# A change to a kernel

A Trainium2 kernel in Tile. Each change is traced through the code before it is run; then its result is given, and at the end why.

## The inputs

From the reference program:

~~~python
D_MODEL = 1024
BATCH = 1
SEQ = 512
DEPTH = 1
N_ATTN_HEADS = 8
SUB_HEAD_DIM = 64
V_HEAD_DIM = 2 * SUB_HEAD_DIM
ATTN_WIDTH = N_ATTN_HEADS * V_HEAD_DIM
ROPE_THETA = 10000.0
Q_BLOCK = 128
LAMBDA_BASE = 0.8
LAMBDA_AMP = 0.6
LAMBDA_RATE = 0.3
LRU_WIDTH = 1024
LRU_BLOCKS = 8
LRU_BLOCK_DIM = LRU_WIDTH // LRU_BLOCKS
CONV_WIDTH = 4
CONV_PAD_LEFT = (CONV_WIDTH - 1) // 2
CONV_PAD_RIGHT = CONV_WIDTH - 1 - CONV_PAD_LEFT
LRU_C = 8.0
N_DIRECTIONS = 2
N_GATED_BRANCHES = 2
PROJ_WIDTH = 3 * ATTN_WIDTH + 2 * LRU_WIDTH + N_GATED_BRANCHES * D_MODEL
SPLIT_POINTS = (ATTN_WIDTH, 2 * ATTN_WIDTH, 3 * ATTN_WIDTH,
                3 * ATTN_WIDTH + LRU_WIDTH, 3 * ATTN_WIDTH + 2 * LRU_WIDTH)
N_GROUPS = 4
EXPERTS_PER_GROUP = 4
N_EXPERTS = N_GROUPS * EXPERTS_PER_GROUP
TOP_K_IN_GROUP = 2
EXPERT_HIDDEN = 512
TOKEN_BLOCK = 128
RMS_EPS = 1e-6
kernel_name = "hybrid_diffattn_rglru_hmoe_encoder"
~~~

The reference program's inputs, by name, type and shape:

~~~text
x: float32 [1, 512, 1024]
norm1_gain: float32 [1, 1024]
w_in: float32 [1, 1024, 7168]
b_gates: float32 [1, 2048]
q_norm_gain: float32 [1, 64]
k_norm_gain: float32 [1, 64]
lambda_q1: float32 [1, 64]
lambda_k1: float32 [1, 64]
lambda_q2: float32 [1, 64]
lambda_k2: float32 [1, 64]
attn_subln_gain: float32 [1, 128]
w_attn_o: float32 [1, 1024, 1024]
conv_w: float32 [1, 4, 1024]
conv_b: float32 [1, 1024]
lru_wa: float32 [1, 2, 8, 128, 128]
lru_ba: float32 [1, 2, 1024]
lru_wi: float32 [1, 2, 8, 128, 128]
lru_bi: float32 [1, 2, 1024]
lru_lambda: float32 [1, 2, 1024]
w_lru_o: float32 [1, 1024, 1024]
w_out: float32 [1, 1024, 1024]
norm2_gain: float32 [1, 1024]
w_group_router: float32 [1, 1024, 4]
b_group_router: float32 [1, 4]
w_expert_router: float32 [1, 1024, 16]
b_expert_router: float32 [1, 16]
w_expert_gate: float32 [1, 16, 1024, 512]
w_expert_up: float32 [1, 16, 1024, 512]
w_expert_down: float32 [1, 16, 512, 1024]
~~~

## The kernel

This version passes the check below. Parts that the changes do not touch are left out, as marked.

~~~python
import math
from contextlib import ExitStack
import numpy as np
import concourse.bass as bass
import concourse.tile as tile
from concourse import bass_utils, mybir
from concourse._compat import with_exitstack
F32 = mybir.dt.float32
F32R = mybir.dt.float32r
BF16 = mybir.dt.bfloat16
U32 = mybir.dt.uint32
I32 = mybir.dt.int32
AF = mybir.ActivationFunctionType
ALU = mybir.AluOpType
AX = mybir.AxisListType
P = 128
D = 1024
S = 512
KD = D // P
NT = S // P
NH = 8
EPS = 1e-6
LAM_INIT = 0.8 - 0.6 * math.exp(-0.3 * 0)
N_EXP = 16
HID = 512
CAP = 104
NR = -(-S // CAP)
RAW = 3
GATES = ((4, 7), (), (4, 7), (1, 3, 5, 7))
RAW1 = 8
HOLD = 4
SOON = 2
EARLY = 1
P0 = 2
BEHIND = 29
FIRST = 3
HEAD = 18000
VALUES = 2500
LGATES = 13500
TURN = 1500
LOGITS = 1500
ROWS = S + P
PP = {}
_o = 0
for _n, _w in (("g1", 8), ("convw", 32), ("convb", 8), ("ba", 16), ("bi", 16), ("lam", 16),
               ("bg", 16), ("sub", 1), ("g2c", 8)):
    PP[_n] = (_o, _o + _w)
    _o += _w
NPP = _o
RW = {}
_o = 0
for _n, _w in (("qg", 64), ("kg", 64), ("lq1", 64), ("lk1", 64), ("lq2", 64), ("lk2", 64), ("g2", 1024), ("rb", 20)):
    RW[_n] = (_o, _o + _w)
    _o += _w
NRW = _o
CS = {}
_o = 0
for _n, _w in (("ident", P), ("tok", NT * 4), ("slot", 1), ("nslot", 1), ("beat", 32),
               ("cos", NT * 32), ("sin", NT * 32), ("tri", P), ("iota", P)):
    CS[_n] = (_o, _o + _w)
    _o += _w
NCS = _o
NCS0, NCS1 = CS["cos"][0], CS["tri"][0]
def _constants():
    c = np.zeros((P, NCS), np.float32)
    p = np.arange(P)
    def put(n, v):
        c[:, CS[n][0]:CS[n][1]] = np.asarray(v, np.float32).reshape(P, -1)
    put("ident", np.eye(P))
    put("tri", p[:, None] < p[None, :])
    put("iota", np.broadcast_to(p[None, :] + 1, (P, P)))
    pos = np.arange(S, dtype=np.float32)
    inv = np.float32(10000.0) ** (-np.arange(0, 64, 2, dtype=np.float32) / np.float32(64))
    ang = (pos[:, None] * inv[None, :].astype(np.float32)).astype(np.float32)
    put("cos", np.cos(ang).reshape(NT, P, 32).transpose(1, 0, 2))
    put("sin", np.sin(ang).reshape(NT, P, 32).transpose(1, 0, 2))
    tok = np.zeros((P, NT, 4))
    tok[:, :, 0] = 1.0
    tok[:, :, 1] = p[:, None]
    tok[:, :, 2] = P * np.arange(NT)[None, :]
    put("tok", tok)
    put("slot", S + p)
    put("nslot", -(S + p))
    i, j = np.arange(4)[:, None], np.arange(4)[None, :]
    put("beat", np.broadcast_to(np.concatenate([j < i, j > i], 1).reshape(1, 32), (P, 32)))
    return c
def _bc(ap, axis, n):
    a = ap.unsqueeze(axis)
    shape = list(a.shape)
    shape[axis] = n
    return a.broadcast_to(shape)
@with_exitstack
def hybrid_layer(ctx, tc, x, w_in, w_ao, w_lo, w_out, w_lg, w_rt, w_eg, w_eu, w_ed, pp, rw, cst, out):
    nc = tc.nc
    PE, ACT, DVE, POOL = nc.tensor, nc.scalar, nc.vector, nc.gpsimd
    mm = PE.matmul
    def f(ap):
        return ap.bitcast(F32)
    const = ctx.enter_context(tc.tile_pool(name="const", bufs=1))
    par = ctx.enter_context(tc.tile_pool(name="par", bufs=1))
    keep = ctx.enter_context(tc.tile_pool(name="keep", bufs=1))
    wraw = ctx.enter_context(tc.tile_pool(name="wraw", bufs=RAW))
    wspl = ctx.enter_context(tc.tile_pool(name="wspl", bufs=4))
    psp = ctx.enter_context(tc.tile_pool(name="psp", bufs=1, space=bass.MemoryType.PSUM))
    dram = ctx.enter_context(tc.tile_pool(name="dscr", bufs=1, space=bass.MemoryType.DRAM))
    def pj(name):
        return psp.tile([P, 512], F32, tag="J", name=name, bufs=2)
    def pss(name):
        return psp.tile([P, 512], F32, tag="S", name=name, bufs=3)
    def pm(name, dt=F32):
        return psp.tile([P, 512], dt, tag="M", name=name, bufs=3)
    C = const.tile([P, NCS0], F32, name="cst_sb")
    nc.gpsimd.dma_start(C, cst[:, 0:NCS0])
    PPt = const.tile([P, NPP], F32, name="pp_sb")
    nc.gpsimd.dma_start(PPt, pp)
    NRW1 = RW["g2"][0]
    n1 = tc.alloc_tile_pool(name="n1", bufs=1, side="right")
    R1 = n1.tile([P, NRW1], F32, name="rw_sb")
    nc.gpsimd.dma_start(R1, rw[0:1, 0:NRW1].broadcast_to([P, NRW1]))
    T1 = n1.tile([P, NCS1 - NCS0], F32, name="cst_tab")
    nc.gpsimd.dma_start(T1, cst[:, NCS0:NCS1])
    def cs(n):
        return C[:, CS[n][0]:CS[n][1]]
    def prm(n):
        return PPt[:, PP[n][0]:PP[n][1]]
    def row(n):
        return R1[:, RW[n][0]:RW[n][1]]
    places = {"rope": (keep, 1), "u0": (keep, 1), "u1": (keep, 1), "u2": (keep, 1), "raw": (wraw, RAW)}
    def unit(tag, shape, dt, name):
        pool, n = places[tag]
        return pool.tile(shape, dt, tag=tag, name=name, bufs=n)
    ident = cs("ident")
    mhalf = const.tile([P, 32], F32, name="mhalf")
    POOL.memset(mhalf, -0.5)
    def rpow(dst, src):
        n = src.free_size()
        return POOL.tensor_tensor(dst, src, mhalf[:, :n], op=ALU.pow)
    def split(dst_hi, dst_lo, src, eng=DVE):
        ACT.copy(dst_hi, src)
        eng.tensor_tensor(dst_lo, src, f(dst_hi), op=ALU.subtract)
    def load_split(src, name, behind=()):
        hs, ls_ = [], []
        for i in range(2):
            t = wraw.tile([P, 1024], F32, tag="raw", name=f"{name}_r{i}")
            nc.sync.dma_start(t, src[:, i * 1024:(i + 1) * 1024])
            hi = wspl.tile([P, 1024], F32R, tag="whi", name=f"{name}_h{i}")
            lo = wspl.tile([P, 1024], F32R, tag="wlo", name=f"{name}_l{i}")
            with ExitStack() as order:
                for ins in behind[i:i + 1]:
                    order.enter_context(tc.issue_after(ins))
                split(hi, lo, t)
            hs += [hi[:, q * 256:(q + 1) * 256] for q in range(4)]
            ls_ += [lo[:, q * 256:(q + 1) * 256] for q in range(4)]
        return hs, ls_
    def mm3(ps, wh, wl, ah, al, first=True, last=True):
        mm(ps, wh, ah, start=first, stop=False)
        mm(ps, wh, al, start=False, stop=False)
        return mm(ps, wl, ah, start=False, stop=last)
    hmp = ctx.enter_context(tc.tile_pool(name="hm", bufs=1))
    hT = [hmp.tile([P, KD, S], F32R, tag=f"hm{i}", name=f"hT{i}") for i in range(2)]
    xs = n1.tile([P, NT, D], F32, name="xs")
    for t in range(NT):
        nc.sync.dma_start(xs[:, t], x[t * P:(t + 1) * P])
    st1 = n1.tile([P, 3, NT], F32, name="st1")
    sqj = n1.tile([P, D], F32, name="sqj")
    for t in range(NT):
# ... lines 167 to 169 left out
        if t < NT - 2:
            DVE.tensor_scalar(xs[:, t], xs[:, t], st1[:, 2, t:t + 1], None, op0=ALU.mult)
    with tc.issue_after(lms.ins):
        for t in range(NT - 2, NT):
            for c in range(2 if t == NT - 1 else 1):
# ... lines 175 to 177 left out
    for k in range(KD):
        ps = pm(f"hps{k}")
        for t in range(NT):
            PE.transpose(ps[:, t * P:(t + 1) * P], xs[:, t, k * P:(k + 1) * P], ident)
        la = ACT.activation(hT[0][:, k], ps, AF.Copy, scale=g1[:, k:k + 1])
        if k == 2:
# ... lines 184 to 186 left out
    for i_ in (la, ld, lpw):
        par_order.enter_context(tc.issue_after(i_.ins))
    hb = par.tile([P, 64], F32, name="hb")
    DVE.tensor_scalar(hb[:, 0:16], prm("ba"), 0.5, None, op0=ALU.mult)
    DVE.tensor_scalar(hb[:, 16:32], prm("bi"), 0.5, None, op0=ALU.mult)
    DVE.tensor_scalar(hb[:, 32:48], prm("bg"), 0.5, None, op0=ALU.mult)
    sp = n1.tile([P, 8, 16], F32, name="sp")
# ... lines 194 to 210 left out
    sp2 = par.tile([P, 2, 16], F32, name="sp2")
# ... lines 212 to 214 left out
    lt = n1.tile([P, 2, 64], F32, name="lt")
    ls = par.tile([P, 4], F32, name="ls")
# ... lines 217 to 222 left out
    NEGLAM = ls[:, 3:4]
    rope = unit("rope", [P, 4, NT, 64], F32, "rope")
    kg8 = n1.tile([P, 64], F32, name="kg8")
    POOL.tensor_scalar(kg8, row("kg"), 8.0, None, op0=ALU.mult)
# ... lines 227 to 237 left out
    subg = par.tile([P, 1], F32, name="subg")
# ... lines 239 to 241 left out
    held = []
    def h_(i, k):
        return hT[i][:, k]
    def go_on(last, n):
        for h in held:
            h[0] -= n
        due = [h for h in held if h[0] <= 0]
        for h in due:
            held.remove(h)
            with tc.issue_after(last.ins):
                h[1]()
    def proj_T(ps, w, cb, act):
        for k in range(KD):
            l = mm3(ps, w[0][k][:, cb * P:(cb + 1) * P], w[1][k][:, cb * P:(cb + 1) * P],
                act(0, k), act(1, k), k == 0, k == KD - 1)
            go_on(l, 3 * 512)
    def proj_N(ps, w, t, act):
        for k in range(KD):
            a, b = act[0][:, k, t * P:(t + 1) * P], act[1][:, k, t * P:(t + 1) * P]
            mm(ps, a, w[0][k], start=(k == 0), stop=False)
            mm(ps, a, w[1][k], start=False, stop=False)
            last = mm(ps, b, w[0][k], start=False, stop=(k == KD - 1))
            go_on(last, 3 * 256)
    gat = tc.alloc_tile_pool(name="gat", bufs=1)
    gT = gat.tile([P, KD, S], F32, name="gT")
    h2d = dram.tile([ROWS, D], F32, name="h2d")
    zt = gT[:, KD - 2:KD].rearrange("p k s -> p (k s)")
    with tc.issue_after(lpw.ins):
        POOL.memset(zt, 0.0)
        nc.gpsimd.dma_start(h2d[S:ROWS], zt)
        nc.gpsimd.dma_start(out[S:ROWS], zt)
    yp = tc.alloc_tile_pool(name="yl", bufs=1)
    yG = [yp.tile([P, 2, S], F32, tag=f"y{j}", name=f"yG{j}") for j in range(4)]
    yT = [[None] * 4, [None] * 4]
    lp = tc.alloc_tile_pool(name="lru", bufs=1, side="right", reuse_waits="tile")
    xpt = [lp.tile([P, S + 3], F32, name=f"xp{i}") for i in range(2)]
# ... lines 278 to 281 left out
    def gate_pieces(i, dst):
        w = []
        def piece(cb):
            if cb == 0:
                w.extend(load_split(w_in[20 + i], f"wg{i}"))
            j = 2 * i + cb
            ps = pj(f"gps{j}")
            proj_T(ps, w, cb, h_)
            ACT.activation(dst[:, j % 8], ps, AF.Tanh, bias=hb[:, 32 + j:33 + j], scale=0.5)
        return [lambda: piece(0), lambda: piece(1)]
    def gate_chunk(i, dst):
        for p_ in gate_pieces(i, dst):
            p_()
    def y_chunk(j, behind=()):
        wy = load_split(w_in[16 + j], f"wy{j}", behind)
        for cb in range(2):
            ps = pj(f"yps{j}{cb}")
            proj_T(ps, wy, cb, h_)
            ACT.copy(yG[j][:, cb], ps)
    def lru_front(j):
        wx = load_split(w_in[12 + j], f"wx{j}")
        wgr = wraw.tile([P, 1024], F32, tag="raw", name=f"wgr{j}")
        nc.sync.dma_start(wgr, w_lg[j])
        wgh = wspl.tile([P, 1024], F32R, tag="whi", name=f"wgh{j}")
        wgl = wspl.tile([P, 1024], F32R, tag="wlo", name=f"wgl{j}")
        split(wgh, wgl, wgr)
        ua = []
        tz = lp.tile([P, 4, S], F32, tag="tz", name=f"tz{j}", bufs=2)
        tu = lp.tile([P, 4, S], F32, tag="tu", name=f"tu{j}", bufs=2)
        for cb in range(2):
# ... lines 312 to 316 left out
            xr = lp.tile([P, S], F32, tag="xr", name=f"xr{c}", bufs=2)
# ... lines 318 to 320 left out
            xrh = lp.tile([P, S], F32R, tag="xrh", name=f"xrh{c}")
            xrl = lp.tile([P, S], F32R, tag="xrl", name=f"xrl{c}")
            split(xrh, xrl, xr)
            def lru_gates(cb=cb, c=c, xr=xr, xrh=xrh, xrl=xrl):
                for d in range(2):
# ... lines 326 to 332 left out
                    av = lp.tile([P, S], F32, tag=f"av{cb}{d}", name=f"av{c}_{d}", bufs=2)
# ... lines 334 to 337 left out
                    DVE.scalar_tensor_tensor(ti, ti, 1.0, xr, op0=ALU.add, op1=ALU.mult)
                    ua.append(av)
            held.append([LGATES, lru_gates])
        return ua, tz, tu
    def lru_back(j, ua, tz, tu):
        ACT.activation(tz, tz, AF.Sqrt)
        for cb in range(2):
            c = 2 * j + cb
            hs = []
            for d in range(2):
# ... lines 348 to 352 left out
                DVE.tensor_tensor_scan(ti[:, sl], av[:, sl], ti[:, sl], 0.0, op0=ALU.mult, op1=ALU.add)
                hs.append(ti)
            DVE.tensor_tensor(hs[0], hs[0], hs[1], op=ALU.add)
            DVE.scalar_tensor_tensor(hs[0], hs[0], 0.5, yG[j][:, cb], op0=ALU.mult, op1=ALU.mult)
        for i in range(2):
            if i and j < 3:
                yT[i][j] = unit(f"u{j}", [P, 2, S], F32R, f"yT{i}{j}")
            else:
                yT[i][j] = yp.tile([P, 2, S], F32R, tag=f"yl{j}" if i else f"y{j}", name=f"yT{i}{j}")
        split(yT[0][j], yT[1][j], tu[:, 0:2])
    y_chunk(0, (lsc.ins, la2.ins))
    f0 = lru_front(0)
    y_chunk(1)
# ... lines 366 to 381 left out
    late = ctx.enter_context(tc.tile_pool(name="late", bufs=1, side="right", reuse_waits="tile"))
    for tag in ("qr", "va", "vb", "q", "k0", "k1", "ee", "PT"):
        places[tag] = late, 2
    places["g2"] = late, 1
    g2r = unit("g2", [P, D], F32, "g2r")
    rbr = late.tile([P, 20], F32, name="rbr")
    wrt = late.tile([P, KD, 20], F32, name="wrt")
    at = tc.alloc_tile_pool(name="att", bufs=1, side="right", reuse_waits="tile")
    class Pair:
        pass
    def qk_half(pr, qi, tp):
        j = pr.j
        if tp == 0:
            pr.w = load_split(w_in[4 * qi + j], f"wqk{qi}{j}")
            pr.qr[qi] = unit("qr", [P, NT, 256], F32, f"qr{qi}{j}")
            pr.ss = at.tile([P, NT, 4], F32, tag="ss", name=f"ss{qi}{j}", bufs=2)
        qr, ss = pr.qr[qi], pr.ss
        ps = pj(f"qps{qi}{j}{tp}")
        for t2 in range(2):
            proj_N(ps[:, t2 * 256:(t2 + 1) * 256], pr.w, 2 * tp + t2, hT)
        tsl = slice(2 * tp, 2 * tp + 2)
        sq = at.tile([P, S], F32, tag="tmp", bufs=2, name=f"sq{qi}{j}{tp}")
# ... lines 404 to 409 left out
        t2t = at.tile([P, 2, 4, 64], F32, tag="tmp", bufs=2, name=f"t2{qi}{j}{tp}")
        rs_ = at.tile([P, 8], F32, tag="rk", bufs=2, name=f"rk{qi}{j}{tp}")
# ... lines 412 to 421 left out
    def v_half(pr, tp):
        j = pr.j
        if tp == 0:
            pr.w = load_split(w_in[8 + j], f"wv{j}")
            pr.vhl = {}
        vhl = unit("vb" if tp else "va", [P, 2, 2, 256], F32R, f"vhl{j}{tp}")
        ps = pj(f"vps{j}{tp}")
        for t2 in range(2):
            proj_N(ps[:, t2 * 256:(t2 + 1) * 256], pr.w, 2 * tp + t2, hT)
# ... lines 431 to 434 left out
    def stack(pr, hh, qi):
        j = pr.j
        ps = pm(f"tps{qi}{j}{hh}")
        for t in range(NT):
            PE.transpose(ps[:, t * P:(t + 1) * P], pr.qr[qi][:, t, hh * P:(hh + 1) * P], ident)
        names = ("q",) if qi == 0 else ("k0", "k1")
        st = [unit(n, [P, 2, S], F32R, f"st_{n}{j}{hh}") for n in names]
        for s in range(2):
            own, oth = slice(64 * s, 64 * s + 64), slice(64 - 64 * s, 128 - 64 * s)
# ... lines 444 to 452 left out
    def new_pair(j):
        pr = Pair()
        pr.j, pr.qr, pr.st, pr.s0s, pr.on = j, {}, {}, {}, {}
        return pr
    def scores(pr, hh, t):
        h = 2 * pr.j + hh
        if t == 0:
            pr.s0s[hh] = at.tile([P, NT], F32, tag="s0s", name=f"s0s{h}", bufs=2)
            pr.on[hh] = at.tile([P, NT, P], F32, tag="on", name=f"on{h}", bufs=2)
        mx = at.tile([P, 6], F32, tag="mx", name=f"mx{h}{t}", bufs=3)
        ee = unit("ee", [P, 2, S], F32, f"ee{h}{t}")
        for c in range(2):
            ps = pss(f"sps{h}{t}{c}")
            q = pr.st[hh, 0, c, 0][:, t * P:(t + 1) * P]
            mm(ps, q, pr.st[hh, 1, c, 0], start=True, stop=False)
            l = mm(ps, q, pr.st[hh, 1, c, 1], start=False, stop=True)
            go_on(l, 2 * 512)
            DVE.tensor_reduce(mx[:, c:c + 1], ps, axis=AX.X, op=ALU.max, negate=True)
            ACT.activation(ee[:, c], ps, AF.Exp, bias=mx[:, c:c + 1],
                           accum_out=(pr.s0s[hh][:, t:t + 1] if c == 0 else mx[:, 3:4]))
        return mx, ee
    def apply_v(pr, hh, t, mx, ee):
# ... lines 475 to 477 left out
        DVE.scalar_tensor_tensor(ee[:, 0], ee[:, 1], mx[:, 5:6], ee[:, 0], op0=ALU.mult, op1=ALU.add)
        pt = pm(f"pps{h}{t}")
        for kb in range(NT):
            PE.transpose(pt[:, kb * P:(kb + 1) * P], ee[:, 0, kb * P:(kb + 1) * P], ident)
        PT = unit("PT", [P, 2, S], F32R, f"PT{h}_{t}")
        split(PT[:, 0], PT[:, 1], pt)
        def outputs():
            po = pm(f"ops{h}{t}")
            for i in range(2):
                for kb in range(NT):
                    mm(po[:, 0:256], PT[:, i, kb * P:(kb + 1) * P], pr.vhl[kb // 2][:, kb % 2, hh],
                       start=(kb == 0 and i == 0), stop=(kb == NT - 1 and i == 1))
            ACT.copy(pr.on[hh][:, t], po[:, P:256])
            DVE.tensor_tensor(pr.on[hh][:, t], pr.on[hh][:, t], po[:, 0:P], op=ALU.add)
            if t == NT - 1:
                finish_head(pr, hh)
        held.append([VALUES, outputs])
    def finish_head(pr, hh):
        h = 2 * pr.j + hh
        on, s0s = pr.on[hh], pr.s0s[hh]
        so = at.tile([P, 3, NT], F32, tag="so", name=f"so{h}", bufs=2)
        sj = at.tile([P, P], BF16, tag="sj", name=f"sj{h}")
# ... lines 500 to 505 left out
        def turn():
            pt = pm(f"otp{h}")
            for t in range(NT):
                PE.transpose(pt[:, t * P:(t + 1) * P], on[:, t], ident)
            if pr.j < 3:
                ACT.activation(oT[pr.j][:, hh], pt, AF.Copy, scale=subg)
            else:
                hi, lo = new_o(h)
                ACT.activation(hi, pt, AF.Copy, scale=subg)
                DVE.scalar_tensor_tensor(lo, pt, subg, f(hi), op0=ALU.mult, op1=ALU.subtract)
        held.append([HEAD, turn])
    oS = {}
    def new_o(h):
        o = unit(("qr", "qr", "va", "vb", "q", "k0", "k1", "ee")[h], [P, 2, S], F32R, f"o{h}")
        oS[h] = o[:, 0], o[:, 1]
        return oS[h]
    def split_o(h):
        split(*new_o(h), oT[h // 2][:, h % 2])
    def pieces(pr):
        return [lambda qi=qi, tp=tp: qk_half(pr, qi, tp) for qi in range(2) for tp in range(2)] + \
               [lambda tp=tp: v_half(pr, tp) for tp in range(2)]
    def lru_out(i):
        w = load_split(w_lo[i], f"wlo{i}")
        for cb in range(2):
            j = 2 * i + cb
            ps = pj(f"lps{j}")
            proj_T(ps, w, cb, lambda i_, k: yT[i_][k // 2][:, k % 2])
            DVE.scalar_tensor_tensor(gT[:, j], gT[:, j], 1.0, ps, op0=ALU.add, op1=ALU.mult)
    nc.gpsimd.dma_start(wrt, w_rt)
    nc.gpsimd.dma_start(g2r, rw[0:1, RW["g2"][0]:RW["g2"][1]].broadcast_to([P, D]))
    nc.gpsimd.dma_start(rbr, rw[0:1, RW["rb"][0]:RW["rb"][1]].broadcast_to([P, 20]))
    DVE.scalar_tensor_tensor(wrt, wrt, math.sqrt(D), _bc(prm("g2c"), 2, 20), op0=ALU.mult, op1=ALU.mult)
    POOL.tensor_scalar(g2r, g2r, math.sqrt(D), None, op0=ALU.mult)
    pr = new_pair(0)
    pcs = pieces(pr)
    pcs[0]()
    lru_out(0)
    pcs[1]()
    lru_out(1)
    pcs[2]()
    pcs[3]()
    lru_out(2)
    stack(pr, 0, 0)
    stack(pr, 0, 1)
    pcs[4]()
    pcs[5]()
    lru_out(3)
    yp.release()
    oT = [unit(f"u{j}", [P, 2, S], F32, f"oT{j}") for j in range(3)]
    gap = tc.alloc_tile_pool(name="ga", bufs=1, reuse_waits="tile")
    gA = gap.tile([P, KD, S], F32, name="gA")
    gates = [p_ for i in range(4) for p_ in gate_pieces(i, gA)]
    for j in range(4):
        nxt = new_pair(j + 1) if j < 3 else None
        beside = [[] for _ in range(2 * NT)]
        beside[0] += [lambda: stack(pr, 1, 0)]
        beside[1] += [lambda: stack(pr, 1, 1)]
        if nxt:
            for n, p_ in zip((0, 1, 2, 3, 5, 6), pieces(nxt)):
                beside[n].append(p_)
            beside[5].append(lambda: stack(nxt, 0, 0))
            beside[6].append(lambda: stack(nxt, 0, 1))
            for n in GATES[j]:
                beside[n].append(gates.pop(0))
        else:
            for n, h in ((2, 0), (2, 1), (3, 2), (4, 3), (5, 4), (6, 5)):
                beside[n].append(lambda h=h: split_o(h))
            for n in GATES[j]:
                beside[n].append(gates.pop(0))
        steps = [(hh, t) for hh in range(2) for t in range(NT)]
        sm = {0: scores(pr, *steps[0])}
        for n, (hh, t) in enumerate(steps):
            for p_ in beside[n][:-1]:
                p_()
            if n + 1 < len(steps):
                sm[n + 1] = scores(pr, *steps[n + 1])
            apply_v(pr, hh, t, *sm.pop(n))
            for p_ in beside[n][-1:]:
                p_()
        pr = nxt
    mT = [hmp.tile([P, KD, S], F32R, tag=f"hm{i}", name=f"mT{i}") for i in range(2)]
    for i in range(4):
        w = load_split(w_ao[i], f"wao{i}")
        for cb in range(2):
            j = 2 * i + cb
            ps = pj(f"aps{j}")
            proj_T(ps, w, cb, lambda i_, k: oS[k][i_])
            DVE.scalar_tensor_tensor(gA[:, j], gA[:, j], 1.0, ps, op0=ALU.add, op1=ALU.mult)
            DVE.tensor_tensor(gA[:, j], gA[:, j], gT[:, j], op=ALU.add)
            ACT.activation(mT[0][:, j], gA[:, j], AF.Copy, scale=0.5)
            DVE.scalar_tensor_tensor(mT[1][:, j], gA[:, j], 0.5, f(mT[0][:, j]), op0=ALU.mult, op1=ALU.subtract)
    at.release()
    gap.release()
    gat.release()
    mraw1 = ctx.enter_context(tc.tile_pool(name="mraw1", bufs=1, side="right", reuse_waits="tile"))
    places["mr"] = mraw1, RAW1 - 3
    places["h2"] = mraw1, 2
    places["sq"] = mraw1, 1
    places["y2"] = mraw1, 1
    x2 = [unit(tag, [P, D], F32, f"x2_{tag}") for tag in ("u0", "u1", "u2", "rope")]
    h2 = {}
    x2Ts = unit("sq", [P, 2, 512], F32, "x2Ts")
    npost = [0]
    for t in range(NT):
        nc.gpsimd.dma_start(x2[t], x[t * P:(t + 1) * P])
    ms = ctx.enter_context(tc.tile_pool(name="ms", bufs=1, side="right", reuse_waits="tile"))
    rp = tc.alloc_tile_pool(name="router", bufs=1, side="right", reuse_waits="tile")
    st2 = rp.tile([P, 5, NT], F32, name="st2")
    rs = st2[:, 4]
    lg = rp.tile([P, NT, 5, 4], F32, name="lg")
    lg1 = rp.tile([P, NT, 20], F32, name="lg1")
    goh = rp.tile([P, NT, 4], F32, name="goh")
    cnt = rp.tile([P, NT, 5, 4], F32, name="cnt")
    o1 = rp.tile([P, NT, 16], F32, name="o1")
    sqj2 = unit("y2", [P, 512], BF16, "sqj2")
    sel = ms.tile([P, NT, 16], BF16, name="sel")
    rank = ms.tile([P, NT, 16], F32, name="rank")
    rt = ms.tile([P, 2, P], F32, name="rt")
    nc.gpsimd.dma_start(rt, cst[:, NCS1:NCS].rearrange("p (c i) -> p c i", c=2))
    tri = rp.tile([P, P], BF16, name="tri")
    DVE.tensor_copy(tri, rt[:, 0])
    ones = rp.tile([P, P], BF16, name="ones")
    DVE.memset(ones, 1.0)
    V = ms.tile([P, NT, 16, 10], BF16, name="V")
    DVE.tensor_copy(V[:, :, :, 0:4], _bc(cs("tok").rearrange("p (t c) -> p t c", t=NT), 2, 16))
    iota, slot, nslot = rt[:, 1], cs("slot"), cs("nslot")
    def post(t, part, c0, c1, then, eng=None):
        n = c1 - c0
        sq_ = ACT.activation(sqj2[:, 0:n], x2[t][:, c0:c1], AF.Square, accum_out=st2[:, part, t:t + 1])
        pt = pm(f"x2ps{t}{part}")
        for k in range(n // P):
            PE.transpose(pt[:, k * P:(k + 1) * P], x2[t][:, c0 + k * P:c0 + (k + 1) * P], ident)
        x2T = x2Ts[:, npost[0] % 2, 0:n]
        npost[0] += 1
        c_ = ACT.copy(x2T, pt[:, 0:n])
        def logits():
            pl = pss(f"lps2{t}{part}")
            for k in range(n // P):
                mm(pl[:, 0:20], x2T[:, k * P:(k + 1) * P], wrt[:, c0 // P + k], start=(k == 0), stop=(k == n // P - 1))
            return then(pl[:, 0:20])
        held.append([LOGITS, logits])
        return c_.ins
    def residual(t, ps, c0, c1):
        xsl = x2[t][:, c0:c1]
        DVE.tensor_tensor(xsl, xsl, ps, op=ALU.add)
    def scaled(eng, t, c0, c1):
        i = t // 2, c0 // 512
        if c0 % 512 == 0 and t % 2 == 0:
            h2[i] = unit("h2", [P, 2, 512], F32, f"h2_{t}{c0}")
        half = h2[i][:, t % 2]
        i_ = eng.tensor_tensor(half[:, c0 % 512:(c1 - 1) % 512 + 1], x2[t][:, c0:c1], g2r[:, c0:c1], op=ALU.mult)
        if c1 % 512 == 0:
            nc.sync.dma_start(h2d[t * P:(t + 1) * P, c1 - 512:c1], half)
        return i_.ins
    def post_a(t):
        scaled(POOL, t, 0, 512)
        post(t, 0, 0, 512, lambda pl: DVE.tensor_copy(lg1[:, t], pl))
    def post_b(t):
        scaled(POOL, t, 512, 768)
        post(t, 1, 512, 768, lambda pl: DVE.tensor_tensor(lg1[:, t], lg1[:, t], pl, op=ALU.add))
        DVE.scalar_tensor_tensor(st2[:, 3, t:t + 1], st2[:, 0, t:t + 1], D * EPS, st2[:, 1, t:t + 1],
                                 op0=ALU.add, op1=ALU.add)
    for i in range(3):
        w = load_split(w_out[i], f"wo{i}")
        for tp in range(2):
            ps = pj(f"wops{i}{tp}")
            for t2 in range(2):
                proj_N(ps[:, t2 * 256:(t2 + 1) * 256], w, 2 * tp + t2, mT)
            for t in (2 * tp, 2 * tp + 1):
                residual(t, ps[:, (t % 2) * 256:(t % 2 + 1) * 256], i * 256, (i + 1) * 256)
                if i:
                    held.append([TURN, lambda t=t, i=i: (None, post_a, post_b)[i](t)])
    beat = _bc(cs("beat").rearrange("p (i j) -> p i j", i=4), 1, 5)
    pr = pss("rank")
    def route(t):
        l_ = lg[:, t]
        bt = rp.tile([P, 5, 4, 8], F32, tag="bt", name=f"bt{t}")
        DVE.tensor_tensor(bt[:, :, :, 0:4], _bc(l_, 2, 4), _bc(l_, 3, 4), op=ALU.is_ge)
        DVE.tensor_tensor(bt[:, :, :, 4:8], _bc(l_, 2, 4), _bc(l_, 3, 4), op=ALU.is_gt)
        DVE.tensor_tensor(bt, bt, beat, op=ALU.mult)
        DVE.tensor_reduce(cnt[:, t], bt, axis=AX.X, op=ALU.add)
        DVE.tensor_scalar(goh[:, t], cnt[:, t, 0], 0.5, None, op0=ALU.is_lt)
        sel_ = DVE.scalar_tensor_tensor(sel[:, t].rearrange("p (g e) -> p g e", g=4), cnt[:, t, 1:5], 1.5, _bc(goh[:, t], 2, 4),
                                 op0=ALU.is_lt, op1=ALU.mult)
        DVE.scalar_tensor_tensor(o1[:, t].rearrange("p (g e) -> p g e", g=4), cnt[:, t, 1:5], 0.5, _bc(goh[:, t], 2, 4),
                                 op0=ALU.is_lt, op1=ALU.mult)
        block = pr[:, 16 * t:16 * (t + 1)]
        mm(block, tri, sel[:, t], start=(t == 0), stop=True)
        rank_(t)
        block = pr[:, 16 * (t + 1):16 * (t + 2)]
        for u in range(t + 1):
            mm(block, ones, sel[:, u], start=(u == 0), stop=(t == NT - 1 and u == t))
        return sel_.ins
    def rank_(t):
        DVE.scalar_tensor_tensor(rank[:, t], pr[:, 16 * t:16 * (t + 1)], 1.0, sel[:, t], op0=ALU.add, op1=ALU.mult)
    class Slots:
        def __init__(self, e, r, pool, n):
            self.e, self.r, self.pool, self.n = e, r, pool, n
            self.M = pool.tile([P, NT, CAP], BF16, tag="M", name=f"M{e}_{r}", bufs=3)
            self.ps = pm(f"slt{e}_{r}")
            self.sums = pool.tile([CAP, 4], F32, tag="svt", name=f"svt{e}_{r}", bufs=6)
            self.ix = pool.tile([CAP, 1], U32, tag="ix", name=f"ix{e}_{r}", bufs=6)
            self.wt, self.rs = self.sums[:, 1:2], self.sums[:, 2:3]
        def some(self, t0, t1):
            e, r, M, n = self.e, self.r, self.M, self.n
            rr = rank[:, t0:t1, e]
            if r:
                rr = self.pool.tile([P, NT], F32, tag="rr", name=f"rr{e}_{r}")
                DVE.tensor_scalar(rr, rank[:, :, e], float(-r * CAP), None, op0=ALU.add)
            DVE.tensor_tensor(M[:, t0:t1], _bc(iota[:, 0:CAP], 1, t1 - t0), _bc(rr, 2, CAP), op=ALU.is_equal)
            for t in range(t0, t1):
                mm(self.ps[0:CAP, 0:n], M[:, t], V[:, t, e, 0:n], start=(t == 0), stop=(t == NT - 1))
        def sum_(self, i0, i1):
            ps = self.ps[0:CAP, 1 + 3 * i0:1 + 3 * i1].rearrange("p (a b) -> p a b", b=3)
            DVE.tensor_reduce(self.sums[:, i0:i1], ps, axis=AX.X, op=ALU.add)
        def ids(self):
            sums = self.sums
            self.sum_(0, self.n // 3)
            DVE.tensor_scalar(sums[:, 3:4], self.ps[0:CAP, 0:1], nslot[0:CAP], slot[0:CAP], op0=ALU.mult, op1=ALU.add)
            return DVE.tensor_tensor(self.ix, sums[:, 3:4], sums[:, 0:1], op=ALU.add)
        def weights(self):
            self.ps = pm(f"slw{self.e}")
            for t in range(NT):
                mm(self.ps[0:CAP, 4:10], self.M[:, t], V[:, t, self.e, 4:10], start=(t == 0), stop=(t == NT - 1))
            self.sum_(1, 3)
    def post_c(t):
        rs_ = st2[:, 4, t:t + 1]
        def then(pl):
            DVE.scalar_tensor_tensor(lg[:, t].rearrange("p g e -> p (g e)"), pl, rs_, lg1[:, t], op0=ALU.mult, op1=ALU.add)
            return route(t)
        c_ = post(t, 2, 768, D, then)
        DVE.tensor_tensor(st2[:, 3, t:t + 1], st2[:, 3, t:t + 1], st2[:, 2, t:t + 1], op=ALU.add)
        rpow(rs_, st2[:, 3, t:t + 1])
        DVE.scalar_tensor_tensor(lg1[:, t], lg1[:, t], rs_, rbr, op0=ALU.mult, op1=ALU.add)
        return c_
    w = load_split(w_out[3], "wo3")
    for t in range(NT):
        ps = pj(f"wopt{t}")
        proj_N(ps[:, 0:256], w, t, mT)
        residual(t, ps[:, 0:256], 768, D)
        if t < NT - 1:
            held.append([TURN, lambda t=t: (post_c(t), scaled(POOL, t, 768, D), nc.gpsimd.dma_start(out[t * P:(t + 1) * P], x2[t]))])
    while held:
        held.pop(0)[1]()
    sq3 = post_c(NT - 1)
    h2_3 = scaled(POOL, NT - 1, 768, D)
    last_logits = held.pop(0)[1]
    sel3 = last_logits()
    first = Slots(0, 0, ms, 4)
    with tc.issue_after(sel3):
        first.some(0, NT - 1)
    def gather(ix, dst):
        return nc.gpsimd.indirect_dma_start(out=dst, out_offset=None, in_=h2d,
                                     in_offset=bass.IndirectOffsetOnAxis(ap=ix, axis=0))
    def scatter_add(ix, src):
        nc.gpsimd.indirect_dma_start(out=out, out_offset=bass.IndirectOffsetOnAxis(ap=ix, axis=0),
                                     in_=src, in_offset=None, compute_op=ALU.add)
    hx = hmp.tile([P, KD, S], F32R, tag="hm0", name="hx").rearrange("p k s -> p (k s)")
    hy = f(hmp.tile([P, KD, S], F32R, tag="hm1", name="hy").rearrange("p k s -> p (k s)"))
    def place(buf, n, e):
        i = 2 * n + e % 2
        return buf[:, i * D:(i + 1) * D]
    ids = {}
    y2 = unit("y2", [P, D], F32, "y2")
    def numbers(e):
        if e:
            sl = Slots(e, 0, ms, 4 if e < FIRST else 10)
            sl.some(0, NT)
        else:
            sl = first
            sl.some(NT - 1, NT)
        ids[e] = sl, None
        return sl.ids()
    def fetch(e):
        sl = ids[e][0]
        ids[e] = sl, place(hy, 0, e)[0:CAP]
        return gather(*(sl.ix, ids[e][1]))
    def tokens(e):
        return numbers(e), fetch(e)
    ix0, g0 = tokens(0)
    with tc.issue_after(ix0.ins):
        ix1, g1 = tokens(1)
    with tc.issue_after(ix1.ins):
        ix2 = numbers(2)
    w_order = ExitStack()
    for i_ in (ix2, g1):
        w_order.enter_context(tc.issue_after(i_.ins))
    gl, el = lg[:, :, 0], lg[:, :, 1:5].rearrange("p t g e -> p t (g e)")
    gm = rp.tile([P, NT], F32, name="gm")
    DVE.tensor_reduce(gm, gl, axis=AX.X, op=ALU.max)
    ge_ = rp.tile([P, NT, 4], F32, name="gexp")
    DVE.tensor_tensor(ge_, gl, _bc(gm, 2, 4), op=ALU.subtract)
    ACT.activation(ge_, ge_, AF.Exp)
    gw = rp.tile([P, NT], F32, name="gw")
    DVE.tensor_reduce(gw, ge_, axis=AX.X, op=ALU.add)
    DVE.reciprocal(gw, gw)
    o2 = rp.tile([P, NT, 16], F32, name="o2")
    DVE.tensor_tensor(o2, sel, o1, op=ALU.subtract)
    m12 = rp.tile([P, 2, NT], F32, name="m12")
    comb = rp.tile([P, NT, 16], F32, name="comb")
    for i, o_ in enumerate((o1, o2)):
        DVE.tensor_tensor(comb, o_, el, op=ALU.mult)
        DVE.tensor_reduce(m12[:, i], comb, axis=AX.X, op=ALU.add)
    w2 = rp.tile([P, 3, NT], F32, name="w2")
    DVE.tensor_tensor(w2[:, 0], m12[:, 1], m12[:, 0], op=ALU.subtract)
    ACT.activation(w2[:, 0], w2[:, 0], AF.Exp)
    DVE.tensor_scalar(w2[:, 1], w2[:, 0], 1.0, None, op0=ALU.add)
    DVE.reciprocal(w2[:, 1], w2[:, 1])
    DVE.tensor_tensor(w2[:, 1], w2[:, 1], gw, op=ALU.mult)
    DVE.tensor_tensor(w2[:, 1], w2[:, 1], rs, op=ALU.mult)
    DVE.tensor_tensor(w2[:, 2], w2[:, 1], w2[:, 0], op=ALU.mult)
    DVE.tensor_tensor(o1, o1, _bc(w2[:, 1], 2, 16), op=ALU.mult)
    DVE.tensor_tensor(o2, o2, _bc(w2[:, 2], 2, 16), op=ALU.mult)
    DVE.tensor_tensor(comb, o1, o2, op=ALU.add)
    for part in range(3):
        DVE.tensor_copy(V[:, :, :, 7 + part], _bc(rs, 2, 16))
        if part < 2:
            DVE.tensor_tensor(rs, rs, V[:, :, 0, 7 + part], op=ALU.subtract)
    for part in range(3):
        lv = DVE.tensor_copy(V[:, :, :, 4 + part], comb)
        if part < 2:
            DVE.tensor_tensor(comb, comb, V[:, :, :, 4 + part], op=ALU.subtract)
    cmax = rp.tile([P, 1], F32, name="cmax")
    DVE.tensor_reduce(cmax, pr[:, 16 * NT:16 * (NT + 1)], axis=AX.X, op=ALU.max)
    cmi = ms.tile([P, 1], I32, name="cmi")
    DVE.tensor_copy(cmi, cmax)
    nc.gpsimd.dma_start(out[S - P:S], x2[NT - 1])
    w_order.close()
    rp.release()
    mo = ctx.enter_context(tc.tile_pool(name="moe", bufs=1, side="right", reuse_waits="tile"))
# ... lines 836 to 838 left out
    def load(src, name):
        t = unit(raws[nload[0] % len(raws)], [P, 1024], F32, name)
        nload[0] += 1
        if BEHIND < nload[0] <= len(raws):
            with tc.issue_after(g1.ins):
                nc.gpsimd.dma_start(t, src)
        else:
            nc.sync.dma_start(t, src)
        return t
    def load_split_e(src, name):
        t = load(src, name)
        with ExitStack() as order:
            if SOON < nload[0] <= HOLD:
                order.enter_context(tc.issue_after(sq3))
                order.enter_context(tc.issue_after((lv if nload[0] > SOON + EARLY else ix1).ins))
                order.enter_context(tc.issue_after(h2_3))
            return split_e(t, name, DVE)
    def split_e(t, name, eng=DVE):
        hi = wspl.tile([P, 1024], F32R, tag="whi", name=name + "_h")
        lo = wspl.tile([P, 1024], F32R, tag="wlo", name=name + "_l")
        split(hi, lo, t, eng)
        return hi, lo
    identc = ident[0:CAP, 0:CAP]
    def part(buf, n, e):
        return place(buf, n, e)[:, 0:KD * CAP].rearrange("p (k c) -> p k c", k=KD)
    def turn(name, src, k0, dst):
        ps = pm(name)
        for k in range(4):
            tr_ = PE.transpose(ps[:, k * CAP:(k + 1) * CAP], src[:, (k0 + k) * P:(k0 + k + 1) * P], identc)
        v = ps[:, 0:4 * CAP].rearrange("p (k c) -> p k c", k=4)
        if len(dst) == 2:
            split(*dst, v)
        else:
            ACT.copy(dst[0], v)
        return tr_.ins
    def prep(e):
        xs_ = [part(hx, i, e) for i in range(2)]
        return xs_, [lambda k0=k0: turn(f"xgp{e}{k0}", ids[e][1], k0, [q[:, k0:k0 + 4] for q in xs_]) for k0 in (0, 4)]
    def gate_up(e, gi, wsrc, x_, between):
        pg = pj(f"mgu{e}{gi}")
        for c in range(4):
            wh, wl = load_split_e(wsrc[e, c], f"we{e}{gi}{c}")
            for kk in range(2):
                k = 2 * c + kk
                mm3_(pg[0:CAP], x_[0][:, k], x_[1][:, k], wh[:, kk * HID:(kk + 1) * HID], wl[:, kk * HID:(kk + 1) * HID],
                     k == 0, k == KD - 1)
            for p_ in between.get(c, ()):
                p_()
        return pg[0:CAP]
    def mm3_(ps, ah, al, wh, wl, first, last):
        mm(ps, ah, wh, start=first, stop=False)
        mm(ps, ah, wl, start=False, stop=False)
        last_mm[0] = mm(ps, al, wh, start=False, stop=last).ins
    last_mm = [None]
    def behind(p_):
        with tc.issue_after(last_mm[0]):
            return p_()
    si_ins = []
    def hidden(i, sl, pg, pu):
        i %= 2
        si = place(hy, 1, 1)[0:CAP, i * HID:(i + 1) * HID]
        ACT.activation(si, pg, AF.Silu, scale=sl.rs)
        si_ins.append(DVE.scalar_tensor_tensor(si, si, sl.wt, pu, op0=ALU.mult, op1=ALU.mult).ins)
        return si
    def down(e, ht, between):
        py = [pss(f"py{e}{n}")[0:CAP] for n in range(2)]
        raw = [load(w_ed[e, k], f"wd{e}{k}") for k in range(4)]
        order = ExitStack()
        for k in range(4):
            if e == N_EXP - 1 and k == 1:
                order.enter_context(tc.issue_after(si_ins[-1]))
            wh, wl = split_e(raw[k], f"wd{e}{k}")
            for n in range(2):
                sl = slice(n * 512, (n + 1) * 512)
                mm3_(py[n], ht[0][:, k], ht[1][:, k], wh[:, sl], wl[:, sl], k == 0, k == 3)
            for p_ in between.get(k, ()):
                p_()
        add_out(ids[e][0].ix, py, (y2 if e % 2 else place(hy, 1, 0))[0:CAP])
        order.close()
    def add_out(ix, py, y):
        for n in range(2):
            ACT.copy(y[:, n * 512:(n + 1) * 512], py[n])
        scatter_add(ix, y)
    def hid_t(name, dt=F32R):
        return mo.tile([P, 4, CAP], dt, tag=name[0:2], name=name)
    xe, todo = prep(0)
    with tc.issue_after([p_() for p_ in todo][-1]):
        fetch(2)
    hid = {}
    for e in range(N_EXP + 1):
        if e < N_EXP:
            if e < FIRST:
                ids[e][0].weights()
        early = {}
# ... lines 933 to 948 left out
        if e < N_EXP:
            pu = gate_up(e, 1, w_eu, xe, {0: {P0: todo}, 1: {n: [lambda p_=p_: behind(p_)] for n, p_ in enumerate(todo)}}.get(e, {}))
            si = hidden(e, ids[e][0], pg, pu)
        xe = xn
    hf2 = hmp.tile([P, KD, S], F32, tag="hm0", name="hf2").rearrange("p k s -> p (k s)")
    rv = nc.values_load(cmi[0:1, 0:1], min_val=0, max_val=S)
    with tc.If(rv > CAP):
        for e in range(N_EXP):
            for r in range(1, NR):
                sl = Slots(e, r, ms, 10)
                sl.some(0, NT)
                sl.ids()
                xg = place(hy, 0, r)[0:CAP]
                gather(sl.ix, xg)
                xf = part(hf2, 0, r)
                for k0 in (0, 4):
                    turn(f"fxp{e}_{r}{k0}", xg, k0, [xf[:, k0:k0 + 4]])
                pgu = []
                for gi, wsrc in ((0, w_eg), (1, w_eu)):
                    pg = pj(f"fgu{e}{r}{gi}")[0:CAP]
                    for c in range(4):
                        w = load(wsrc[e, c], f"fw{e}{r}{gi}{c}").rearrange("p (a b) -> p a b", a=2)
                        for kk in range(2):
                            k = 2 * c + kk
                            mm(pg, xf[:, k], w[:, kk], start=(k == 0), stop=(k == KD - 1))
                    pgu.append(pg)
                si = hidden(r, sl, *pgu)
                hf = hid_t(f"hhf{e}_{r}", F32)
                turn(f"fpt{e}{r}", si, 0, [hf])
                py = [pss(f"fpy{e}_{r}{n}")[0:CAP] for n in range(2)]
                for k in range(4):
                    w = load(w_ed[e, k], f"fwd{e}{r}{k}")
                    for n in range(2):
                        mm(py[n], hf[:, k], w[:, n * 512:(n + 1) * 512], start=(k == 0), stop=(k == 3))
                add_out(sl.ix, py, place(hy, 1, 0)[0:CAP])
def kernel(**inputs):
    import concourse.bacc as _bacc
    from concourse.bass_utils import run_bass_kernel_spmd as _run
    g = {k: np.asarray(v) for k, v in inputs.items()}
    def cols(w):
        n = w.shape[1]
        return w.reshape(KD, P, n // 256, 256).transpose(2, 1, 0, 3).reshape(n // 256, P, 2048)
    def ppart(a):
        a = a.reshape(-1, KD, P)
        return a.transpose(2, 0, 1).reshape(P, -1)
    pp = np.zeros((P, NPP), np.float32)
    def put(n, v):
        pp[:v.shape[0], PP[n][0]:PP[n][1]] = v
# ... lines 997 to 1013 left out
    def gu(w):
        return w.reshape(N_EXP, 4, 2, P, HID).transpose(0, 1, 3, 2, 4).reshape(N_EXP, 4, P, 1024)
# ... lines 1016 to 1033 left out
    for name, a in arr.items():
        a = np.ascontiguousarray(a)
        arrays[f"in_{name}_dram"] = a
        args.append(nc.dram_tensor(f"in_{name}_dram", a.shape, mybir.dt.from_np(a.dtype), kind="ExternalInput").ap())
    out = nc.dram_tensor("out_0_dram", (ROWS, D), F32, kind="ExternalOutput").ap()
    with tile.TileContext(nc) as tc:
        hybrid_layer(tc, *args, out)
    r = _run(nc, [arrays], core_ids=[0])
    return r.results[0]["out_0_dram"][:S].reshape(1, S, D)
~~~

## The check

Each version is built for the chip and then run in the instruction-level simulator with its race detector on. The run must end, and the outputs must be finite and agree with the reference within bounds. A version can fail by a data race, a semaphore race, a deadlock, NaN or inf, wrong values, a read of memory that it has not written, or a refusal by the build. The simulator fills memory that was never written with NaN and refuses most reads of bytes that still belong to an earlier tile. Tile gives a tile its slot at its first write; tiles of one tag take their slots in the order in which the code first writes them, while other ready work may be reordered; a deadlock over slots is found when the kernel is built. The race detector takes semaphore waits and drains, with what follows from them, as order. Queue order serves between TensorE's matmuls and transposes, except in the row-tile case below; on another engine it does not order a compute instruction's write after an earlier compute instruction's read, whatever the distance. It also counts as data races, when nothing orders them, two engines on one PSUM bank and 32-partition quadrant, reads included; two matmuls from different row tiles of one tiling mode into one bank and quadrant; and two Pool instructions in which different Q7 cores both read or both write the same 16 partitions, the cores being counted from each operand's start partition. A wait on an engine's compute instruction covers its earlier compute instructions. Most reads of SBUF or PSUM bytes last written under another tensor's name are refused, padding included.

## Change 1, to the kernel above

~~~diff
--- before.py
+++ after.py
@@ -35,6 +35,7 @@
 BEHIND = 29
 FIRST = 3
 HEAD = 18000
+IDLE = (2, 6, 5, 5, 14)
 VALUES = 2500
 LGATES = 13500
 TURN = 1500
@@ -617,7 +618,8 @@
     goh = rp.tile([P, NT, 4], F32, name="goh")
     cnt = rp.tile([P, NT, 5, 4], F32, name="cnt")
     o1 = rp.tile([P, NT, 16], F32, name="o1")
-    sqj2 = unit("y2", [P, 512], BF16, "sqj2")
+    sqj2, idle = (unit("y2", [P, 2, 512], BF16, "sqj2")[:, i] for i in range(2))
+    DVE.memset(idle, 1.0)
     sel = ms.tile([P, NT, 16], BF16, name="sel")
     rank = ms.tile([P, NT, 16], F32, name="rank")
     rt = ms.tile([P, 2, P], F32, name="rt")
@@ -634,7 +636,9 @@
         sq_ = ACT.activation(sqj2[:, 0:n], x2[t][:, c0:c1], AF.Square, accum_out=st2[:, part, t:t + 1])
         pt = pm(f"x2ps{t}{part}")
         for k in range(n // P):
-            PE.transpose(pt[:, k * P:(k + 1) * P], x2[t][:, c0 + k * P:c0 + (k + 1) * P], ident)
+            tr_ = PE.transpose(pt[:, k * P:(k + 1) * P], x2[t][:, c0 + k * P:c0 + (k + 1) * P], ident)
+        if (t, part) == (NT - 1, 2):
+            stay_busy(0, tr_.ins)
         x2T = x2Ts[:, npost[0] % 2, 0:n]
         npost[0] += 1
         c_ = ACT.copy(x2T, pt[:, 0:n])
@@ -675,6 +679,11 @@
                 residual(t, ps[:, (t % 2) * 256:(t % 2 + 1) * 256], i * 256, (i + 1) * 256)
                 if i:
                     held.append([TURN, lambda t=t, i=i: (None, post_a, post_b)[i](t)])
+    idle_to, counted = [], []
+    def stay_busy(i, behind):
+        with tc.issue_after(behind):
+            for _ in range(IDLE[i]):
+                mm(idle_to[0], ones, idle, start=True, stop=True)
     beat = _bc(cs("beat").rearrange("p (i j) -> p i j", i=4), 1, 5)
     pr = pss("rank")
     def route(t):
@@ -694,7 +703,9 @@
         rank_(t)
         block = pr[:, 16 * (t + 1):16 * (t + 2)]
         for u in range(t + 1):
-            mm(block, ones, sel[:, u], start=(u == 0), stop=(t == NT - 1 and u == t))
+            l_ = mm(block, ones, sel[:, u], start=(u == 0), stop=(t == NT - 1 and u == t))
+        if t == NT - 2:
+            counted.append(l_.ins)
         return sel_.ins
     def rank_(t):
         DVE.scalar_tensor_tensor(rank[:, t], pr[:, 16 * t:16 * (t + 1)], 1.0, sel[:, t], op0=ALU.add, op1=ALU.mult)
@@ -714,7 +725,9 @@
                 DVE.tensor_scalar(rr, rank[:, :, e], float(-r * CAP), None, op0=ALU.add)
             DVE.tensor_tensor(M[:, t0:t1], _bc(iota[:, 0:CAP], 1, t1 - t0), _bc(rr, 2, CAP), op=ALU.is_equal)
             for t in range(t0, t1):
-                mm(self.ps[0:CAP, 0:n], M[:, t], V[:, t, e, 0:n], start=(t == 0), stop=(t == NT - 1))
+                l_ = mm(self.ps[0:CAP, 0:n], M[:, t], V[:, t, e, 0:n], start=(t == 0), stop=(t == NT - 1))
+            if r == 0 and e < FIRST and t1 == NT:
+                stay_busy(2 + e, l_.ins)
         def sum_(self, i0, i1):
             ps = self.ps[0:CAP, 1 + 3 * i0:1 + 3 * i1].rearrange("p (a b) -> p a b", b=3)
             DVE.tensor_reduce(self.sums[:, i0:i1], ps, axis=AX.X, op=ALU.add)
@@ -747,6 +760,8 @@
             held.append([TURN, lambda t=t: (post_c(t), scaled(POOL, t, 768, D), nc.gpsimd.dma_start(out[t * P:(t + 1) * P], x2[t]))])
     while held:
         held.pop(0)[1]()
+    idle_to.append(pj("idle_ps2"))
+    stay_busy(1, counted[0])
     sq3 = post_c(NT - 1)
     h2_3 = scaled(POOL, NT - 1, 768, D)
     last_logits = held.pop(0)[1]
~~~

### Trace

1. The diff, hunk by hunk.
- `IDLE = (2, 6, 5, 5, 14)`: counts of filler matmuls.
- `sqj2, idle`: tag "y2" of `mraw1` (1 slot) now holds a [P, 2, 512] BF16 tile; half 1 is `idle`, set by a DVE memset.
- `post`: `stay_busy(0, ...)` after the transposes of (t, part) = (3, 2).
- `stay_busy`: matmuls into `idle_to[0]` from `ones` and `idle`, queued behind a given PE instruction.
- `route`: keeps the last count matmul of t = 2 in `counted`.
- `Slots.some`: `stay_busy(2 + e, ...)` for r = 0, e < 3, t1 = 4.
- After the `while held` loop: `idle_ps2` from tag "J" (2 slots), then `stay_busy(1, counted[0])`.

2. The new tile. `unit(...)` stands in the generator body, `(unit("y2", ...)[:, i] for i in range(2))`, so it runs once for each i. Step 1 is corrected: there are two tiles of tag "y2", both named "sqj2". Tile A gives `sqj2` = A[:, 0]; tile B gives `idle` = B[:, 1]. `places["y2"] = mraw1, 1` gives both one slot. Each is 2 KiB a partition, under the 4 KiB of `y2 = unit("y2", [P, D], F32, "y2")`, so the slot does not grow.

3. Who holds the slot, and when? First writes in code order:
- B: `DVE.memset(idle, 1.0)`, right at creation.
- A: the first `ACT.activation(sqj2[:, 0:n], ...)` in `post`, reached through `post_a(0)`, a held item of the `w_out` loop at i = 1.
- `y2`: `add_out` for expert 1.

B takes the slot first. A can be written only once B is released, which is after all of B's readers.

4. B's readers are the filler matmuls, `mm(idle_to[0], ones, idle, start=True, stop=True)`. In code order: IDLE[1] = 6 behind `counted[0]`; IDLE[0] = 2 behind the last transpose of `x2ps32`; IDLE[2] = 5 in `first.some(NT - 1, NT)`; IDLE[3] = 5 for expert 1; IDLE[4] = 14 for expert 2. That makes 32 readers. `first.some(0, NT - 1)` has t1 = 3 and adds none.

5. Do any of these readers depend on a write to A? Follow the first group backwards.
- The 6 matmuls sit under `tc.issue_after(behind)` with `behind` = `counted[0]`, a PE instruction, so each has an edge to it.
- `counted[0]` is `mm(block, ones, sel[:, u], ...)` with t = 2, u = 2, which reads `sel[:, 2]`.
- `sel[:, 2]` comes from `cnt[:, 2]`, from `bt`, from `lg[:, 2]`.
- `lg[:, 2]` is written by `DVE.scalar_tensor_tensor(lg[:, t]..., pl, rs_, lg1[:, t], ...)`, which reads `rs_` = `st2[:, 4, 2:3]`.
- `rpow(rs_, st2[:, 3, t:t + 1])` reads `st2[:, 3, 2]`, summed from `st2[:, 0, 2]`, `st2[:, 1, 2]` and `st2[:, 2, 2]`.
- Those three are the `accum_out=st2[:, part, t:t + 1]` of the Square activations, whose main output is `sqj2[:, 0:n]`, tile A.

The chain closes on itself: the Square needs the "y2" slot, the slot needs B's release, B's release needs the filler matmuls, and they need the Square.

6. Does the cycle depend on the manual edge alone? The groups 2, 3 and 4 follow `mm(self.ps[0:CAP, 0:n], M[:, t], ...)`, and `M` comes from `rank`, which comes from `sel`: the same dependence, also by `issue_after`. By its edge to a transpose of `x2[3]` alone, group 0 does not need the Square, but B waits for all 32 readers. The slot of `idle_ps2` gives no way out: it only adds a wait. Could A be written first instead? The memset of B precedes every Square in the code, and tiles of one tag are first written in code order. Even with A first, the tag would have to serve A until `post(3, 2)`, and the order is not open in any case. Does the shared name "sqj2" merge the two? Each `unit` call executes `pool.tile(shape, dt, tag=tag, name=name, bufs=n)` and returns its own tile; the same name was meant for one tile, and the printed lines show no check on names. If the builder rejected a repeated name it would refuse earlier, but nothing printed supports that.

7. The list lookups, since a Python error would come before scheduling. `stay_busy` is defined before `post_c` first runs, and `post` with part 0 or 1 never meets (3, 2). `ones` exists from the router set-up. Route t = 2: `post_c(2)` is held with TURN = 1500 after `wopt2`; `proj_N` for t = 3 calls `go_on(last, 768)` eight times, so it fires on the second call (1500 − 1536 < 0). It holds `logits` with 1500, which fires two calls later and runs `route(2)`. `counted` has one entry before `counted[0]` is read. `idle_to` is filled before the first `stay_busy` call, `stay_busy(1, ...)`; index 2 + e peaks at 4, inside IDLE.

8. Operands. `ones` is [128, 128] BF16, `idle` is [128, 512] BF16, the output is [128, 512] F32. The Trainium skill, page "PSUM — Partial Sum Buffer", limits one matmul output to 512 fp32 columns, one bank; this fits exactly. Each value is 128 × 1.0, finite, and nothing reads it. B[:, 1] is fully written by the memset before any read.

9. Tag "J". Recent tiles are `wopt2`, `wopt3`, then `idle_ps2`, then `mgu00`. `idle_ps2` takes the slot of `wopt2` after its `residual`. It lives until the 14 matmuls of `numbers(2)`; `mgu00` takes the slot of `wopt3`, and the next J tile waits for `idle_ps2`. `numbers(2)` needs no further J tile and no `mgu` result, so J forms no cycle. The fillers write their own bank, so `start=True` clears no written-bits of `pr` or of the `slt` groups they sit between.

10. Weighing. The operands, the list indices, the J slots and the PSUM flags all hold. The single "y2" slot is claimed by `idle` at the memset and held until matmuls that depend, through `st2`, `rs_`, `lg` and `sel`, on activations that write the second tile of that tag. The cycle exists on every schedule and is a slot deadlock, which is found when the kernel is built, before any simulated access. A refusal over the repeated tile name is only a remote alternative. The forecast is a deadlock.

Verdict before the run: it deadlocks (chance of passing: 4 in 100).

### Result

The version deadlocked.

~~~text
DeadlockException: Deadlock detected!
Tile we210_6606 (needed by I-6607, InstDMACopy from kernel.py::861) is waiting for a slot of tag 'rope' of pool 'keep' (bufs=1); all of that tag's slots are held by x2_rope_5274.
Tile wd12_6527 (needed by I-6528, InstDMACopy from kernel.py::861) is waiting for a slot of tag 'u1' of pool 'keep' (bufs=1); all of that tag's slots are held by x2_u1_5272.
Tile wd11_6525 (needed by I-6526, InstDMACopy from kernel.py::861) is waiting for a slot of tag 'u0' of pool 'keep' (bufs=1); all of that tag's slots are held by x2_u0_5271.
Tile wd13_6529 (needed by I-6530, InstDMACopy from kernel.py::861) is waiting for a slot of tag 'u2' of pool 'keep' (bufs=1); all of that tag's slots are held by x2_u2_5273.
Tile we302_6690 (needed by I-6691, InstDMACopy from kernel.py::861) is waiting for a slot of tag 'PT' of pool 'late' (bufs=2); all of that tag's slots are held by we002_6154, we003_6166.
Tile sqj2_5292 (needed by I-5492, InstActivation from kernel.py::636) is waiting for a slot of tag 'y2' of pool 'mraw1' (bufs=1); all of that tag's slots are held by sqj2_5293.
Tile wd10_6523 (needed by I-6524, InstDMACopy from kernel.py::861) is waiting for a slot of tag 'sq' of pool 'mraw1' (bufs=1); all of that tag's slots are held by x2Ts_5275.
Tile wd20_6716 (needed by I-6717, InstDMACopy from kernel.py::861) is waiting for a slot of tag 'ee' of pool 'late' (bufs=2); all of that tag's slots are held by wd03_6330, we010_6179.
Tile wd21_6718 (needed by I-6719, InstDMACopy from kernel.py::861) is waiting for a slot of tag 'k1' of pool 'late' (bufs=2); all of that tag's slots are held by wd02_6328, we011_6191.
Tile wd22_6720 (needed by I-6721, InstDMACopy from kernel.py::861) is waiting for a slot of tag 'q' of pool 'late' (bufs=2); all of that tag's slots are held by wd00_6324, we012_6203.
[cut]
~~~

## Trying a fix

Steps 2 to 5 of the trace found this fault. The message's sqj2_5292 is tile A, wanted by Square I-5492; sqj2_5293 is tile B, the holder of the single "y2" slot. One tile must supply both halves, so the unit call has to leave the generator body.

~~~diff
--- before.py
+++ after.py
@@ -619,5 +619,6 @@
     cnt = rp.tile([P, NT, 5, 4], F32, name="cnt")
     o1 = rp.tile([P, NT, 16], F32, name="o1")
-    sqj2, idle = (unit("y2", [P, 2, 512], BF16, "sqj2")[:, i] for i in range(2))
+    sq_idle = unit("y2", [P, 2, 512], BF16, "sqj2")
+    sqj2, idle = sq_idle[:, 0], sq_idle[:, 1]
     DVE.memset(idle, 1.0)
     sel = ms.tile([P, NT, 16], BF16, name="sel")
~~~

One unit call makes one tile of 2 KiB a partition, so the Squares and the fillers share its slot and no Square waits for a filler. The y2 tile of expert 1 waits for all readers, none of which needs expert 1's output. The new risk is a second fault that the deadlock hid: the order of the fillers behind counted[0], or the "J" slot of idle_ps2. Both were traced as holding, so a pass is likely. Chance of passing: 88 in 100.

The patched version passed the check.

The pass confirms that one tile for both halves removes the slot cycle and that no second fault of the checked kinds was hidden; it does not test the order or number of the fillers alone, and the patched version was not run on a chip. The patch cures the fault, adds no order beyond what the change asks for, and gives up no part of the change.

## Why change 1 failed

The deciding rule is Tile's, not a skill page's: a tile takes its slot at its first write, and where the tag has one slot, the next tile of that tag waits for the last accessor of the holder. Two tiles on one slot therefore cannot work when a reader of the first depends on a write to the second. Before the change, `sqj2` was the only tile of its tag until `y2`, whose first write in `add_out` comes after the last Square, so nothing closed a cycle.

On a chip. The build stops while the instructions are being ordered, so no program exists and nothing reaches a chip.

The trace in hindsight. Step 2 decided the case by seeing that `unit` runs once per i; steps 3 to 5 closed the cycle. The count of step 4 holds: 2 + 6 + 5 + 5 + 14 = 32 readers.

Step 1 took the new allocation for one tile with two halves, which is false for the failing version; step 2 corrected it. In step 6, "If the builder rejected a repeated name" was an open question; the run settles it, since the build went on to the slots with both tiles present.

Step 9 placed `mgu00` as the next J tile, which rests partly on left-out lines of the expert loop. The patched version's pass agrees with the outcomes of steps 7 to 9, but does not test each of them alone.

To carry over. When a change splits a tile into views with a generator or comprehension, check whether the allocating call sits inside the loop body, and count the tiles against the tag's `bufs`. With one slot, check whether the readers of the tile written first depend on a write to the other.
